# A change to a kernel

A Trainium2 kernel in Tile for eight cores. Each change is traced through the code before it is run; then its result is given, and at the end why.

## The inputs

From the reference program:

~~~python
D_MODEL = 1024
BATCH = 1
SEQ = 1024
DEPTH = 1
CHUNK = 64
EPS = 1e-6
CONV_CH = D_MODEL
CONV_WIDTH = 31
SGU_CH = D_MODEL
SGU_GROUPS = 8
SGU_GROUP_CH = SGU_CH // SGU_GROUPS
SGU_BLOCK = 128
IN_WIDTH = 2 * CONV_CH + 2 * SGU_CH + 2 * D_MODEL
PEER_HEADS = 8
PEER_N_KEYS = 128
PEER_N_EXPERTS = PEER_N_KEYS * PEER_N_KEYS
PEER_TOPK = 16
PEER_D_KEY = 256
PEER_D_HALF = PEER_D_KEY // 2
PEER_TOKEN_BLOCK = 128
kernel_name = "hybrid_conv_sgu_peer_adaln_block"
_drawn_inputs = setup_float32
def setup_float32(seed: int = 0) -> dict:
    key = jax.random.key(0)
    ks = jax.random.split(key, 24)
    f32 = jnp.float32
    L, D = DEPTH, D_MODEL
    def nrm(k, shape, scale):
        return jax.random.normal(k, shape, f32) * scale
    return {
        "x": nrm(ks[0], (BATCH, SEQ, D), 1.0),
        "c": nrm(ks[1], (BATCH, D), 1.0),
        "w_ada": nrm(ks[2], (L, D, 6 * D), 0.5 * D ** -0.5),
        "b_ada": nrm(ks[3], (L, 6 * D), 0.01),
        "g_norm1": 1.0 + nrm(ks[4], (L, D), 0.02),
        "w_in": nrm(ks[5], (L, D, IN_WIDTH), D ** -0.5),
        "conv_dw_w": nrm(ks[6], (L, CONV_WIDTH, CONV_CH), CONV_WIDTH ** -0.5),
        "conv_dw_b": nrm(ks[7], (L, CONV_CH), 0.01),
        "conv_ln_g": 1.0 + nrm(ks[8], (L, CONV_CH), 0.02),
        "conv_ln_b": nrm(ks[9], (L, CONV_CH), 0.01),
        "w_conv_out": nrm(ks[10], (L, CONV_CH, D), CONV_CH ** -0.5),
        "sgu_ln_g": 1.0 + nrm(ks[11], (L, SGU_CH), 0.02),
        "sgu_ln_b": nrm(ks[12], (L, SGU_CH), 0.01),
        "w_spatial": nrm(ks[13], (L, SGU_GROUPS, SGU_BLOCK, SGU_BLOCK), SGU_BLOCK ** -0.5),
        "b_spatial": 1.0 + nrm(ks[14], (L, SGU_GROUPS, SGU_BLOCK), 0.02),
        "w_sgu_out": nrm(ks[15], (L, SGU_CH, D), SGU_CH ** -0.5),
        "w_out": nrm(ks[16], (L, D, D), D ** -0.5),
        "g_norm2": 1.0 + nrm(ks[17], (L, D), 0.02),
        "w_query": nrm(ks[18], (L, D, PEER_HEADS * PEER_D_KEY), D ** -0.5),
        "sub_keys": nrm(ks[19], (L, PEER_HEADS, 2, PEER_N_KEYS, PEER_D_HALF), PEER_D_HALF ** -0.5),
        "expert_u": nrm(ks[20], (L, PEER_N_EXPERTS, D), D ** -0.5),
        "expert_v": nrm(ks[21], (L, PEER_N_EXPERTS, D), 1.0),
        "g_final": 1.0 + nrm(ks[22], (D,), 0.02),
    }
def setup_float32(seed=0):
    import zlib
    import numpy as np
    out = dict(_drawn_inputs(seed))
    spreads = {}
    factors = {'g_norm1': 3.98,
     'conv_dw_b': 64.0,
     'conv_ln_g': 200.0,
     'conv_ln_b': 200.0,
     'sgu_ln_g': 99.017,
     'sgu_ln_b': 200.0,
     'b_spatial': 85.835,
     'g_final': 22.046,
     'g_norm2': 46.895}
    for name, (base, spread) in spreads.items():
        noise = np.random.default_rng([zlib.crc32(name.encode()), seed]).standard_normal(out[name].shape)
        drawn = base * np.exp(spread * noise) if base else spread * noise
        out[name] = jnp.asarray(drawn.astype(out[name].dtype))
    for name, factor in factors.items():
        out[name] = (out[name] * factor).astype(out[name].dtype)
    return out
def setup_inputs():
    return {k: jnp.asarray(v).astype(jnp.bfloat16) for k, v in setup_float32(0).items()}
~~~

## The kernel

This version passes the check below. Parts that the changes do not touch are left out, as marked.

~~~python
from concourse import mybir
import concourse.bass as bass
from concourse.masks import make_identity
from concourse.kernels.custom_comms.mesh import tile_mesh_einops_device
BF = mybir.dt.bfloat16
F32 = mybir.dt.float32
U32 = mybir.dt.uint32
ALU = mybir.AluOpType
ACT = mybir.ActivationFunctionType
AX = mybir.AxisListType
EIGHT = ("core_a", "core_b", "hbm")
GROUPS = [list(range(8))]
EPS = 1e-6
DVE_TAPS = 17
ND = 96
NS = 32
STEPS = 32
PT = 48
GT = 7
GS = 10
SPANS = ((0, 48, 64), (48, 32, 0), (80, 16, 64), (96, 32, 32))
def input_shard_spec():
    return {
        "conv_dw_w": (None, None, EIGHT),
        "conv_dw_b": (None, EIGHT),
    }
def kernel(tc, ins, outs):
    nc = tc.nc
    V, S, T = nc.vector, nc.scalar, nc.tensor
    pid = nc.sync.partition_id()
    def a2a(out, in_, pattern):
        tile_mesh_einops_device(tc, out, in_, rearrange=pattern, replica_groups=GROUPS)
    def gather(out, in_, pattern):
        tile_mesh_einops_device(tc, out, in_, repeat=pattern, replica_groups=GROUPS)
    with tc.sbuf_pool(name="sb", bufs=1) as pool, tc.psum_pool(name="ps", bufs=1) as pp, \
            tc.manual_schedule(engines={mybir.EngineType.PE, mybir.EngineType.SP, mybir.EngineType.DVE, mybir.EngineType.Activation, mybir.EngineType.Pool}):
        def t2(shape, dtype=BF, name="t2"):
            return pool.tile(shape, dtype, name=name, tag="t2k", bufs=8)
        def t4(shape, dtype=F32, name="t4"):
            return pool.tile(shape, dtype, name=name, tag="t4k", bufs=4)
        def mm(shape, dtype=F32, name="mm"):
            return pp.tile(shape, dtype, name=name, tag="mm", bufs=6)
        def sm(shape, dtype=F32, name="sm"):
            return pp.tile(shape, dtype, name=name, tag="sm", bufs=2)
        def keep(shape, dtype, name):
            return pool.tile(shape, dtype, name=name)
# ... lines 47 to 59 left out
        def rsqrt(out, in_, scale=1.0):
            n, f = out.shape
            V.tensor_scalar(out=out, in0=in_, scalar1=scale, scalar2=EPS, op0=ALU.mult, op1=ALU.add)
            nc.gpsimd.tensor_tensor(out=out, in0=out, in1=mhalf[0:n, 0:f], op=ALU.pow)
        epsb = keep([128, 1], F32, "epsb")
        nc.gpsimd.memset(epsb[:], EPS)
        def rsqrt_act(out, in_):
            S.activation(out=out, in_=in_, func=ACT.Sqrt, bias=epsb[0:out.shape[0], :])
            V.reciprocal(out, out)
# ... lines 69 to 72 left out
        DEP = mybir.DependencyInfo(mybir.DependencyClass.Sync, mybir.DependencyReason.DATA)
        def load(out, in_, after=None):
            d = nc.sync.dma_start(out=out, in_=in_)
            if after is not None:
                tc.add_manual_dep(d.ins, after.ins.name, DEP, reason="keep the exchange's path free")
            if len(issued) >= 4:
                tc.add_manual_dep(d.ins, issued[-4].ins.name, DEP, reason="pace the loads")
            issued.append(d)
        def rows(eng, tile_, dst, ap, n):
            eng.dma_start(out=tile_[dst:dst + n, :], in_=ap.rearrange("o (r c) -> (o r) c", c=128))
        rows(nc.sync, cr, 0, ins["c"][:, :], 8)
        rows(S, br, 0, ins["g_norm1"][:, :], 8)
        xt = pool.tile([128, 8, 1024], BF, name="xt", tag="s16a")
        wada = pool.tile([128, 8, 768], BF, name="wada", tag="wada")
        wav = ins["w_ada"][0].rearrange("(k p) c -> p k c", p=128)
        win = pool.tile([128, 6, 8, 128], BF, name="win", tag="gr0")
        wiv = ins["w_in"][0].rearrange("(k p) (s g c) -> p s k g c", p=128, s=6, g=8)
        def load_x(i, eng_load):
            eng_load(xt[:, i, :], ins["x"][0, i * 128:(i + 1) * 128, :])
        def load_win(s_, eng_load):
            eng_load(win[:, s_], wiv[:, s_, :, bass.ds(pid, 1), :].rearrange("p k o c -> p k (o c)"))
        def plain(o, i):
            nc.sync.dma_start(out=o, in_=i)
# ... lines 96 to 106 left out
        UT = pool.tile([128, 8, 2048], BF, name="UT", tag="s32u")
        sgu = pool.tile([128, 8, 1024], BF, name="sgu", tag="s32q")
# ... lines 109 to 116 left out
        S.activation(out=th[:], in_=cv[:], func=ACT.Tanh, scale=0.5)
# ... lines 118 to 124 left out
        def stats(i, act):
            junk = UT[:, i, 0:1024]
            if act:
                S.activation(out=junk, in_=xt[:, i, :], func=ACT.Square, accum_out=ssq[:, i:i + 1])
            else:
                V.scalar_tensor_tensor(out=junk, in0=xt[:, i, :], scalar=1.0, in1=xt[:, i, :],
                                       op0=ALU.mult, op1=ALU.mult, accum_out=ssq[:, i:i + 1])
        def diag(qt):
            cl = slice(2 * qt, 2 * qt + 2)
            nc.gpsimd.tensor_scalar(out=rr[:, cl], in0=ssq[:, cl], scalar1=1.0 / 1024, scalar2=EPS, op0=ALU.mult, op1=ALU.add)
            nc.gpsimd.tensor_tensor(out=rr[:, cl], in0=rr[:, cl], in1=mhalf[:, 0:2], op=ALU.pow)
            for i in (2 * qt, 2 * qt + 1):
                nc.gpsimd.tensor_scalar(out=dr[:, i, :], in0=ident[:], scalar1=rr[:, i:i + 1], scalar2=None, op0=ALU.mult)
        nT = pool.tile([128, 8, 1024], BF, name="nT", tag="s16b")
        def xhat_mm(qt):
            res = []
            for h in range(4):
                ps = mm([128, 2, 256], name="xps")
                for k in (0, 1):
                    for i in range(2):
                        T.matmul(ps[:, k, i * 128:(i + 1) * 128], lhsT=xt[:, 2 * qt + i, (2 * h + k) * 128:(2 * h + k + 1) * 128],
                                 rhs=dr[:, 2 * qt + i, :], start=True, stop=True)
                res.append(ps)
            return res
        def xhat_out(qt, pss):
            for k in (0, 2, 1, 3, 4, 6, 5, 7):
                dst = nT[:, k, qt * 256:(qt + 1) * 256]
                ps = pss[k // 2][:, k % 2, :]
                if k // 2 % 2 == 0:
                    S.activation(out=dst, in_=ps, func=ACT.Identity, scale=sc1[:, k:k + 1], bias=modT[:, k:k + 1])
                else:
                    V.tensor_scalar(out=dst, in0=ps, scalar1=sc1[:, k:k + 1], scalar2=modT[:, k:k + 1],
                                    op0=ALU.mult, op1=ALU.add)
        modT = keep([128, 48], F32, "modT")
        modb = keep([128, 6], F32, "modb")
        def modulation(j0, nj):
            mps = sm([128, nj, 2], name="mps")
            for j in range(nj):
                for k in range(8):
                    T.matmul(mps[:, j, :], lhsT=wada[:, k, (j0 + j) * 128:(j0 + j + 1) * 128], rhs=c2[:, k, :],
                             start=(k == 0), stop=(k == 7))
            return mps
        def modulation_out(mps, j0, nj):
            ml = keep([128, nj], F32, "modl%d" % j0)
            V.tensor_reduce(out=ml[:], in_=mps[:], axis=AX.X, op=ALU.add)
            V.tensor_tensor(out=modb[:, j0:j0 + nj], in0=ml[:], in1=vc[:, 8 + j0:8 + j0 + nj], op=ALU.add)
        def modulation_send(j0, nj):
            gather(modT[:, 8 * j0:8 * (j0 + nj)].rearrange("p (r j) -> p r j", r=8), modb[:, j0:j0 + nj], "R p j -> S p R j")
        stats(0, True)
        stats(1, False)
        diag(0)
# ... lines 176 to 184 left out
        modulation_send(0, 2)
        load_win(1, load)
        load_x(5, load)
        load_win(0, load)
        load_x(6, load)
        load_x(7, load)
        stats(2, True)
        stats(3, False)
        diag(1)
        load(wada[:, :, 256:768], wav[:, :, bass.ds(pid * 512 + 2048, 512)])
        for s_ in (3, 2):
            load_win(s_, load)
        rows(nc.sync, vr, 32, ins["conv_ln_g"][:, :], 8)
        rows(nc.sync, vr, 40, ins["conv_ln_b"][:, :], 8)
        rows(nc.sync, vr, 48, ins["g_norm2"][:, :], 8)
        nc.sync.dma_start(out=vr[56:64, :], in_=ins["g_final"].rearrange("(r c) -> r c", c=128))
        load(wsr[:], ins["w_spatial"][0].rearrange("g i j -> i g j"))
        load(gB, ins["sgu_ln_g"][0:1, :].partition_broadcast(128))
        load(bB, ins["sgu_ln_b"][0:1, :].partition_broadcast(128))
        load(bsB, ins["b_spatial"].rearrange("o g i -> o (g i)").partition_broadcast(128))
        load(xo, ins["x"][0, bass.ds(pid * 128, 128), :])
        for s_ in (4, 5):
            load_win(s_, load)
        uring = pool.tile([128, 6, 1024], BF, name="uring", tag="wada")
        uraw = []
        euv = ins["expert_u"].rearrange("o (r i p) d -> (o r) i p d", r=8, p=128)
        def load_u(n):
            for i in range(len(uraw), min(len(uraw) + n, done_u[0] + 6, 16)):
                u_ = uring[:, i % 6, :]
                load(u_, euv[bass.ds(pid, 1), i].rearrange("o p d -> (o p) d"))
                uraw.append(u_)
        done_u = [0]
        def u_transposes(n, pick=lambda i: True, hold=False, get=None, between=()):
            between = list(between)
            held = []
            for i in range(done_u[0], min(done_u[0] + n, 16)):
                load_u(i + 1 - len(uraw) if i >= len(uraw) else 0)
                ps = (get or sm)([128, 8, 128], BF, name="ups")
                for k in range(8):
                    if between:
                        between.pop(0)()
                    T.transpose(ps[:, k, :], uraw[i][:, k * 128:(k + 1) * 128], ident[:])
                held.append((i, ps, pick(i)))
                if not hold:
                    u_out(held)
                    held = []
                done_u[0] += 1
            return held
        def u_out(held):
            for i, ps, act in held:
                if act:
                    S.activation(out=UT[:, :, i * 128:(i + 1) * 128], in_=ps[:], func=ACT.Copy)
                else:
                    V.tensor_copy(UT[:, :, i * 128:(i + 1) * 128], ps[:])
        wcs = pool.tile([128, 2, 8, 1024], BF, name="wcs", tag="s32w")
# ... lines 240 to 244 left out
        sc2 = keep([128, 8], F32, "sc2")
        zp = t4([128, 30 + 1024], BF, name="zp")
        V.memset(zp[:, 0:30], 0.0)
        def pT(s_, hf):
            ps = mm([128, 512], name="pps")
            for k in range(8):
                T.matmul(ps[:], lhsT=win[:, s_, k, :], rhs=nT[:, k, hf * 512:(hf + 1) * 512], start=(k == 0), stop=(k == 7))
            return ps
        def pq(s_, qt):
            ps = mm([128, 256], name="pq")
            for k in range(8):
                T.matmul(ps[:], lhsT=win[:, s_, k, :], rhs=nT[:, k, qt * 256:(qt + 1) * 256], start=(k == 0), stop=(k == 7))
            return ps
        def zgate(qt):
            pg = pq(1, qt)
            return pg
        def ztanh(pg):
            tg = t2([128, 256], F32, name="tg")
            S.activation(out=tg[:], in_=pg[:], func=ACT.Tanh, scale=0.5)
            return tg
        def zval(qt, tg):
            pv = pq(0, qt)
            V.scalar_tensor_tensor(out=zp[:, 30 + qt * 256:30 + (qt + 1) * 256], in0=tg[:], scalar=1.0, in1=pv[:],
                                   op0=ALU.add, op1=ALU.mult)
        acc = t4([128, 1024], F32, name="acc")
        first = 31 - DVE_TAPS
        def dve_taps(pairs):
            for hf, k in pairs:
                ah = acc[:, hf * 512:(hf + 1) * 512]
                src = zp[:, k + hf * 512:k + hf * 512 + 512]
                if k == first:
                    V.tensor_scalar(out=ah, in0=src, scalar1=dwh[:, k:k + 1], scalar2=dwb, op0=ALU.mult, op1=ALU.add)
                else:
                    V.scalar_tensor_tensor(out=ah, in0=src, scalar=dwh[:, k:k + 1], in1=ah, op0=ALU.mult, op1=ALU.add)
        xhat_out(0, early)
        def warm_up(n):
            spin = mm([128, 128], name="spin")
            for i in range(n):
                T.matmul(spin[:], lhsT=zero[:], rhs=ident[:], start=True, stop=True)
        warm_up(14)
        pg0 = zgate(0)
        early = xhat_mm(1)
        stats(4, True)
        tg0 = ztanh(pg0)
        stats(5, False)
# ... lines 290 to 292 left out
        pg1 = zgate(1)
        stats(6, True)
        stats(7, False)
        diag(3)
# ... lines 297 to 309 left out
        for q in range(8):
            load(wcs[:, 1, q:q + 1], wsv[:, q:q + 1])
        for q in range(8):
            load(wcs[:, 0, q:q + 1], wcv[:, q:q + 1])
        early = xhat_mm(3)
        pg2 = zgate(2)
# ... lines 316 to 337 left out
        S.activation(out=vt[:, 32:64], in_=vps2[:], func=ACT.Copy)
        nc.gpsimd.memset(wsr[0:64, :, 64:128], 0.0)
        vrx = t2([128, 8, 128], name="vrx")
        a2a(vrx[:], vs[:], "R p S f -> S p R f")
        us = t2([128, 8, 128], name="us")
        for hf in range(2):
            ps = pT(2, hf)
            S.activation(out=us[:].rearrange("p a b -> p (a b)")[:, hf * 512:(hf + 1) * 512], in_=ps[:], func=ACT.Copy)
        ur = t2([128, 8, 128], name="ur")
        a2a(ur[:], us[:], "R p S f -> S p R f")
        def conv_mm(hf):
            ps = mm([128, 512], name="cps")
            for k in range(first):
                T.matmul(ps[:], lhsT=dg[:, k, :], rhs=zp[:, k + hf * 512:k + hf * 512 + 512], start=(k == 0), stop=(k == first - 1))
            return ps
        zs = t2([128, 8, 128], name="zs")
        def conv_out(hf, ps):
            V.tensor_tensor(out=zs[:].rearrange("p a b -> p (a b)")[:, hf * 512:(hf + 1) * 512], in0=ps[:],
                            in1=acc[:, hf * 512:(hf + 1) * 512], op=ALU.add)
# ... lines 357 to 377 left out
        for g in range(8):
            T.transpose(wps[:, g, :], wsr[:, g, :], ident[:])
        wsT = t2([128, 8, 128], name="wsT")
        S.activation(out=wsT[:], in_=wps[:], func=ACT.Copy)
        xps = sm([128, 8, 128], BF, name="xops")
        for k in range(8):
            T.transpose(xps[:, k, :], xo[:, k * 128:(k + 1) * 128], ident[:])
        xoT = t2([128, 8, 128], name="xoT")
        S.activation(out=xoT[:], in_=xps[:], func=ACT.Copy)
        c1 = conv_mm(1)
        dve_taps(h1[len(h0):])
        conv_out(1, c1)
        V.tensor_scalar(out=g1h[:], in0=modT[:, 16:24], scalar1=0.5, scalar2=None, op0=ALU.mult)
        V.scalar_tensor_tensor(out=sc2[:], in0=modT[:, 32:40], scalar=1.0, in1=gn2, op0=ALU.add, op1=ALU.mult)
        zr = t2([128, 8, 128], name="zr")
        wo = pool.tile([128, 8, 1024], BF, name="wo", tag="s16a")
        wov = ins["w_out"][0].rearrange("(k p) c -> p k c", p=128)
        gs_ = pool.tile([128, 8, 2, 128], BF, name="gs_", tag="t4k", bufs=4)
        for s_ in (4, 5):
            for hf in range(2):
                ps = pT(s_, hf)
                S.activation(out=gs_[:, 4 * hf:4 * hf + 4, s_ - 4, :], in_=ps[:].rearrange("p (a b) -> p a b", a=4),
                             func=ACT.Tanh, scale=0.5)
            if s_ == 4:
                for q in range(8):
                    load(wo[:, q:q + 1], wov[:, q:q + 1])
        gr = pool.tile([128, 8, 2, 128], BF, name="gr", tag="t4k", bufs=4)
        a2a(zr[:], zs[:], "R p S f -> S p R f")
        a2a(gr[:].rearrange("p r s f -> p r (s f)"), gs_[:].rearrange("p r s f -> p r (s f)"), "R p S f -> S p R f")
        identf = keep([128, 128], F32, "identf")
        V.tensor_copy(identf[:], ident[:])
        gt = t2([128, 8, 128], name="gt")
        for q in range(2):
            ps = mm([128, 4, 128], name="mixps")
            for i in range(4):
                g = 4 * q + i
                T.matmul(ps[:, i, :], lhsT=vl[:, g * 128:(g + 1) * 128], rhs=wsT[:, g, :], start=True, stop=True)
            mx = t2([128, 4, 128], name="mx")
            V.tensor_tensor(out=mx[:], in0=ps[:], in1=bsB.rearrange("p (g i) -> p g i", g=8)[:, 4 * q:4 * q + 4, :], op=ALU.add)
            got_gt = V.tensor_tensor(out=gt[:, 4 * q:4 * q + 4, :], in0=mx[:], in1=ur[:, 4 * q:4 * q + 4, :], op=ALU.mult)
        u_transposes(2)
        held = u_transposes(1, hold=True)
        zq = t2([128, 8, 128], name="zq")
        S.activation(out=zq[:, 0:4, :], in_=zr[:, 0:4, :], func=ACT.Square)
        V.tensor_tensor(out=zq[:, 4:8, :], in0=zr[:, 4:8, :], in1=zr[:, 4:8, :], op=ALU.mult)
        u_out(held)
        S.activation(out=warm[:], in_=mhalf[:, 0:1], func=ACT.Silu)
        skr = t4([128, 16, 128], BF, name="skr")
        load(skr[:], ins["sub_keys"][0].rearrange("h p k d -> k (h p) d"), after=got_gt)
        load_u(3)
        wq = pool.tile([128, 8, 2048], BF, name="wq", tag="s32q")
        wqv = ins["w_query"][0].rearrange("(k p) c -> p k c", p=128)
        for q in range(3):
            load(wq[:, q], wqv[:, q])
        sps = mm([128, 2], name="sps")
        for k in range(8):
            T.matmul(sps[:, 0:1], lhsT=zr[:, k, :], rhs=ones[:, 0:1], start=(k == 0), stop=(k == 7))
        for k in range(8):
            T.matmul(sps[:, 1:2], lhsT=zq[:, k, :], rhs=ones[:, 0:1], start=(k == 0), stop=(k == 7))
        mu = keep([128, 2], F32, "mu")
        V.tensor_copy(mu[:], sps[:])
        var = keep([128, 1], F32, "var")
        V.scalar_tensor_tensor(out=var[:], in0=mu[:, 0:1], scalar=mu[:, 0:1], in1=mu[:, 1:2], op0=ALU.mult, op1=ALU.subtract)
        V.tensor_scalar(out=var[:], in0=var[:], scalar1=0.0, scalar2=None, op0=ALU.min)
        rs = keep([128, 1], F32, "rs")
        rsqrt(rs[:], var[:], -1.0)
        dz = t2([128, 2, 128], F32, name="dz")
        V.tensor_scalar(out=dz[:, 0, :], in0=identf[:], scalar1=mu[:, 0:1], scalar2=rs[:], op0=ALU.mult, op1=ALU.mult)
        S.activation(out=dz[:, 1, :], in_=identf[:], func=ACT.Copy, scale=rs[:])
        mb = t4([128, 8, 128], F32, name="mb")
        def proj(q, w, src):
            ps = mm([128, 4, 128], name="prj")
            for i in range(4):
                for k in range(8):
                    T.matmul(ps[:, i, :], lhsT=w[:, k, (4 * q + i) * 128:(4 * q + i + 1) * 128], rhs=src[:, k, :],
                             start=(k == 0), stop=(k == 7))
            return ps
        pb = [proj(0, wcs[:, 1], gt)]
        bps = mm([128, 2, 128], name="bps")
        T.matmul(bps[:], lhsT=onef[:], rhs=dz[:], start=True, stop=True)
        pb.append(proj(1, wcs[:, 1], gt))
        held = u_transposes(2, lambda i: False, hold=True)
        load_u(2)
        for q in range(3, 6):
            load(wq[:, q], wqv[:, q])
        zh = t4([128, 8, 128], F32, name="zh")
        z2 = t2([128, 8, 128], name="z2")
        for q in range(4):
            kk = slice(2 * q, 2 * q + 2)
            V.tensor_tensor(out=zh[:, kk, :], in0=zr[:, kk, :], in1=bps[:, 1:2, :].to_broadcast([128, 2, 128]), op=ALU.mult)
            V.tensor_tensor(out=zh[:, kk, :], in0=zh[:, kk, :], in1=bps[:, 0:1, :].to_broadcast([128, 2, 128]), op=ALU.subtract)
            for k in (2 * q, 2 * q + 1):
                S.activation(out=z2[:, k, :], in_=zh[:, k, :], func=ACT.Silu, scale=lng[:, k:k + 1], bias=lnb[:, k:k + 1])
        for q in range(2):
            V.scalar_tensor_tensor(out=mb[:, 4 * q:4 * q + 4, :], in0=gr[:, 4 * q:4 * q + 4, 1, :], scalar=1.0, in1=pb[q][:],
                                   op0=ALU.add, op1=ALU.mult)
        u_out(held)
        S.activation(out=warm[:], in_=onef[:, 0:1], func=ACT.Sqrt)
        mg = t2([128, 8, 128], name="mg")
        for q in range(2):
            ps = proj(q, wcs[:, 0], z2)
            tm = t2([128, 4, 128], F32, name="tm")
            V.scalar_tensor_tensor(out=tm[:], in0=gr[:, 4 * q:4 * q + 4, 0, :], scalar=1.0, in1=ps[:], op0=ALU.add, op1=ALU.mult)
            V.tensor_tensor(out=mg[:, 4 * q:4 * q + 4, :], in0=tm[:], in1=mb[:, 4 * q:4 * q + 4, :], op=ALU.add)
        skT = t4([128, 16, 128], BF, name="skT")
        for q in range(2):
            ps = sm([128, 8, 128], BF, name="skps")
            for i in range(8):
                T.transpose(ps[:, i, :], skr[:, 8 * q + i, :], ident[:])
            if q:
                V.tensor_copy(skT[:, 8:16, :], ps[:])
            else:
                S.activation(out=skT[:, 0:8, :], in_=ps[:], func=ACT.Copy)
        u_transposes(2, lambda i: i % 2 == 0)
        load_u(6)
        for q in range(6, 8):
            load(wq[:, q], wqv[:, q])
        hT = keep([128, 8, 128], F32, "hT")
        hq = t2([128, 8, 128], name="hq")
        for q in range(2):
            ps = proj(q, wo[:], mg)
            for i in range(4):
                k = 4 * q + i
                V.scalar_tensor_tensor(out=hT[:, k, :], in0=ps[:, i, :], scalar=g1h[:, k:k + 1], in1=xoT[:, k, :],
                                       op0=ALU.mult, op1=ALU.add)
                if q:
                    S.activation(out=hq[:, k, :], in_=hT[:, k, :], func=ACT.Square)
            if not q:
                S.activation(out=hq[:, 0:4, :], in_=hT[:, 0:4, :], func=ACT.Square)
        held = u_transposes(2, lambda i: i % 2 == 0, hold=True)
        warm_up(6)
        rps = mm([128, 1], name="rps")
        for k in range(8):
            T.matmul(rps[:], lhsT=hq[:, k, :], rhs=ones[:, 0:1], start=(k == 0), stop=(k == 7))
        warm_up(7)
        r2 = keep([128, 1], F32, "r2")
        rsqrt_act(r2[:], rps[:])
        S.activation(out=warm[:], in_=mhalf[:, 0:1], func=ACT.Gelu_apprx_tanh)
        more = u_transposes(1, hold=True, get=mm)
        warm_up(6)
        dn = t2([128, 128], F32, name="dn")
        V.tensor_scalar(out=dn[:], in0=identf[:], scalar1=r2[:], scalar2=None, op0=ALU.mult)
        nps = mm([128, 128], name="nps")
        T.matmul(nps[:], lhsT=onef[:], rhs=dn[:], start=True, stop=True)
        more += u_transposes(1, lambda i: False, hold=True, get=mm)
        warm_up(7)
        n2f = t4([128, 8, 128], F32, name="n2f")
        n2 = t2([128, 8, 128], name="n2")
        for q in range(4):
            kk = slice(2 * q, 2 * q + 2)
            V.tensor_tensor(out=n2f[:, kk, :], in0=hT[:, kk, :], in1=nps[:].unsqueeze(1).to_broadcast([128, 2, 128]), op=ALU.mult)
            for k in (2 * q, 2 * q + 1):
                if k not in (3, 5, 7):
                    S.activation(out=n2[:, k, :], in_=n2f[:, k, :], func=ACT.Identity, scale=sc2[:, k:k + 1], bias=modT[:, 24 + k:25 + k])
                else:
                    V.tensor_scalar(out=n2[:, k, :], in0=n2f[:, k, :], scalar1=sc2[:, k:k + 1], scalar2=modT[:, 24 + k:25 + k],
                                    op0=ALU.mult, op1=ALU.add)
        n2a = pool.tile([128, 8, 8, ND], BF, name="n2a", tag="s16b")
# ... lines 536 to 538 left out
        key = pool.tile([128, 16, 128], U32, name="key", tag="s16a")
        keyf = key[:].bitcast(F32)
        def scores(q, qT):
            ss = mm([128, 4, 128], name="scps")
            for i in range(4):
                T.matmul(ss[:, i, :], lhsT=qT[:, i, :], rhs=skT[:, 4 * q + i, :], start=True, stop=True)
            V.scalar_tensor_tensor(out=key[:, 4 * q:4 * q + 4, :], in0=ss[:].bitcast(U32), scalar=0xFFFFFF80,
                                   in1=jiota[:].unsqueeze(1).to_broadcast([128, 4, 128]),
# ... lines 547 to 554 left out
        topk = pool.tile([128, 2400], U32, name="topk", tag="gr0")
        used = [0]
        def carve(a, b, dtype):
            n = a * b
            ap = topk[:, used[0]:used[0] + n]
            used[0] += n
            if dtype != U32:
                ap = ap.bitcast(dtype)
            return ap.rearrange("p (a b) -> p a b", a=a)
        tv = carve(16, 16, F32)
        pend = None
        for q in range(4):
            ps = mm([128, 4, 128], name="qps")
            if q == 0:
                load_u(6)
                more += u_transposes(1, lambda i: False, hold=True, get=mm, between=[
                    lambda k=k, ps=ps: T.matmul(ps[:, 0, :], lhsT=wq[:, k, 0:128], rhs=n2[:, k, :], start=(k == 0), stop=(k == 7))
                    for k in range(8)])
                u_out(held)
                u_out(more)
            for i in range(1 if q == 0 else 0, 4):
                c = 4 * q + i
                for k in range(8):
                    T.matmul(ps[:, i, :], lhsT=wq[:, k, c * 128:(c + 1) * 128], rhs=n2[:, k, :], start=(k == 0), stop=(k == 7))
            if pend is not None:
                scores(q - 1, pend)
            qT = t2([128, 4, 128], name="qT")
            S.activation(out=qT[:], in_=ps[:], func=ACT.Copy)
            pend = qT
        Vt = pool.tile([128, 16, 1024], BF, name="Vt", tag="s32q")
        vv = ins["expert_v"].rearrange("o (r i p) d -> p (o r) i d", r=8, p=128)
        for q in range(8):
            load(Vt[:, 2 * q:2 * q + 2, :], vv[:, bass.ds(pid, 1), 2 * q:2 * q + 2, :].rearrange("p o i d -> p (o i) d"))
        ga_ = pool.tile([128, 16384], BF, name="ga_", tag="s32w")
        ga = ga_[:, 0:16 * 8 * ND].rearrange("p (i r t) -> p i r t", i=16, r=8)
        def phase_a(st):
            i, th_ = divmod(st, 2)
            ps = mm([128, 4, ND], name="aps")
            for k in range(8):
                T.matmul(ps[:], lhsT=UT[:, k, i * 128:(i + 1) * 128], rhs=n2a[:, 4 * th_:4 * th_ + 4, k, 0:ND],
                         start=(k == 0), stop=(k == 7))
            S.activation(out=ga[:, i, 4 * th_:4 * th_ + 4, :], in_=ps[:], func=ACT.Gelu_apprx_tanh)
        u_transposes(1)
        scores(3, pend)
        u_transposes(1)
        phase_a(0)
        n2r = t2([128, 8, 128], name="n2r")
        for st in range(1, GT):
            phase_a(st)
            if st < 3:
                u_transposes(1)
            if st in (2, 3):
                ps = mm([128, 4, 128], name="nrp")
                for i in range(4):
                    T.matmul(ps[:, i, :], lhsT=n2x[:, 4 * (st - 2) + i].rearrange("p j t -> p (j t)"), rhs=ident[:], start=True, stop=True)
                S.activation(out=n2r[:, 4 * (st - 2):4 * (st - 2) + 4, :], in_=ps[:], func=ACT.Copy)
        tvu = tv.bitcast(U32)
# ... lines 612 to 621 left out
        def candidates(out, first_, second, op):
            off = 0
            for a, nb in ((0, 16), (1, 8), (2, 5), (3, 4), (4, 3)):
                V.tensor_tensor(out=out[:, :, off:off + nb], in0=first_[:, :, a:a + 1].to_broadcast([128, 8, nb]),
                                in1=second[:, :, 0:nb], op=op)
                off += nb
            for a in (5, 6, 7):
                V.tensor_tensor(out=out[:, :, off:off + 2], in0=first_[:, :, a:a + 1].to_broadcast([128, 8, 2]),
                                in1=second[:, :, 0:2], op=op)
                off += 2
            V.tensor_tensor(out=out[:, :, off:off + 8], in0=first_[:, :, 8:16],
                            in1=second[:, :, 0:1].to_broadcast([128, 8, 8]), op=op)
# ... lines 634 to 659 left out
        S.activation(out=ex, in_=d2.bitcast(F32), func=ACT.Exp, bias=1.0)
# ... lines 661 to 674 left out
        iot = t2([128, 128, 8], name="iot")
        nc.gpsimd.iota(iot[:], pattern=[[1, 128], [0, 8]], base=0, channel_multiplier=0, allow_small_or_imprecise_dtypes=True)
        for st in range(GT, GS):
            phase_a(st)
        tps = sm([128, 3, 128], BF, name="tps")
        for i in range(3):
            T.transpose(tps[:, i, :], trio[:, i, :], ident[:])
        triT = keep([128, 3, 128], BF, "triT")
        sxp = mm([128, 3, STEPS], name="sxp")
        for j in range(4):
            T.matmul(sxp[:], lhsT=pick[:, j, :], rhs=trio[:].rearrange("p r (s j) -> p r s j", j=4)[:, :, :, j],
                     start=(j == 0), stop=(j == 3))
        sx = keep([128, 3, STEPS], F32, "sx")
        V.tensor_copy(sx[:], sxp[:])
        sidx = keep([128, STEPS], U32, "sidx")
        V.scalar_tensor_tensor(out=sidx[:], in0=sx[:, 0, :], scalar=128.0, in1=sx[:, 1, :], op0=ALU.mult, op1=ALU.add)
        V.tensor_copy(triT[:], tps[:])
        gt_early = pool.tile([128, 8192], BF, name="gt_early", tag="gr0")
        chunk_span = [p for p in range(3) for _ in range(SPANS[p][1] // 8)]
        def gate_view(ap, p):
            return ap.rearrange("p (r i t) -> p r i t", r=8, i=16)
        Gr = [gate_view(gt_early[:, 0:6144], 0), gate_view(ga_[:, 16 * 8 * ND:], 1), gate_view(gt_early[:, 6144:], 2)]
        Gsend = []
        gv = pool.tile([128, 8, 1024], BF, name="gv", tag="s16a")
        def send_g(p, dst):
            a2a(dst.rearrange("p r i t -> p r (i t)"), Gsend[p].rearrange("p (s i) t -> p s (i t)", s=8), "R p S f -> S p R f")
        def one_hots(ch):
            t0 = ch * 8
            oa = t2([128, 128, 8], name="oa")
            ob = t2([128, 128, 8], name="ob")
            def bc(r):
                return triT[:, r, t0:t0 + 8].unsqueeze(1).to_broadcast([128, 128, 8])
            V.tensor_tensor(out=oa[:], in0=iot[:], in1=bc(0), op=ALU.is_equal)
            V.tensor_tensor(out=ob[:], in0=iot[:], in1=bc(1), op=ALU.is_equal)
            V.tensor_tensor(out=ob[:], in0=ob[:], in1=bc(2), op=ALU.mult)
            return oa, ob
        def gate_chunk(ch, oa, ob):
            p = chunk_span[ch]
            t0, n, _ = SPANS[p]
            c0 = ch - t0 // 8
            if c0 == 0:
                if p == 0:
                    gw = pool.tile([128, 128, n], BF, name="gw", tag="wada")
                    Gsend.append(gw[:])
                else:
                    Gsend.append(gv[:, 4 * p - 4:4 * p - 4 + n // 8, :].rearrange("p a b -> p (a b)").rearrange("p (j t) -> p j t", t=n))
            for q in range(2):
                ps = mm([128, 4, 128], name="gps")
                for t in range(4):
                    T.matmul(ps[:, t, :], lhsT=ob[:, :, q * 4 + t], rhs=oa[:, :, q * 4 + t], start=True, stop=True)
                l0 = c0 * 8 + q * 4
                S.activation(out=Gsend[p][:, :, l0:l0 + 4], in_=ps[:].rearrange("p t j -> p j t"), func=ACT.Copy)
            if c0 == n // 8 - 1:
                send_g(p, Gr[p])
        def gate_mult(p, i):
            t0, n, _ = SPANS[p]
            V.tensor_tensor(out=ga[:, i, :, t0:t0 + n], in0=ga[:, i, :, t0:t0 + n],
                            in1=Gr[p][:, :, i, :], op=ALU.mult)
        def fetch(dst, table, st):
            nc.gpsimd.indirect_dma_start(out=dst, out_offset=None, in_=ins[table][0],
                                         in_offset=bass.IndirectOffsetOnAxis(ap=sidx[:, st:st + 1], axis=0))
        urows, nxt = {}, [0, 0, 0]
        dots = keep([128, STEPS], F32, "dots")
        hs = keep([128, STEPS], F32, "hs")
        hsel = keep([128, STEPS, NS], BF, "hsel")
        def fetch_u(n):
            for st in range(nxt[0], min(nxt[0] + n, STEPS)):
                if st % 2 == 0:
                    t_ = t4([128, 2, 1024], BF, name="urow")
                    urows[st], urows[st + 1] = t_[:, 0], t_[:, 1]
                fetch(urows[st], "expert_u", st)
                nxt[0] += 1
        hdone = [0]
        def dot(n, by_dve=False):
            for st in range(nxt[1], min(nxt[1] + n, STEPS)):
                r_ = urows.pop(st)
                if by_dve:
                    V.scalar_tensor_tensor(out=r_, in0=r_, scalar=1.0, in1=n2r[:].rearrange("p k c -> p (k c)"),
                                           op0=ALU.mult, op1=ALU.mult, accum_out=dots[:, st:st + 1])
                else:
                    V.tensor_tensor(out=r_, in0=r_, in1=n2r[:].rearrange("p k c -> p (k c)"), op=ALU.mult)
                    S.activation(out=r_, in_=r_, func=ACT.Copy, accum_out=dots[:, st:st + 1])
                nxt[1] += 1
                if st % 2:
                    fetch_u(2)
                if st % 4 == 1:
                    weigh(st // 4)
        def weigh(groups):
            if groups > hdone[0]:
                g = slice(4 * hdone[0], 4 * groups)
                n = g.stop - g.start
                hdone[0] = groups
                S.activation(out=hs[:, g], in_=dots[:, g], func=ACT.Gelu_apprx_tanh)
                V.tensor_tensor(out=hs[:, g], in0=hs[:, g], in1=sx[:, 2, g], op=ALU.mult)
                V.tensor_tensor(out=hsel[:, g, :], in0=sel[:].unsqueeze(1).to_broadcast([128, n, NS]),
                                in1=hs[:, g].unsqueeze(2).to_broadcast([128, n, NS]), op=ALU.mult)
        def vslot(st):
            return vslots[st % 24]
        def fetch_v(n):
            for st in range(nxt[2], min(nxt[2] + n, STEPS)):
                fetch(vslot(st), "expert_v", st)
                nxt[2] += 1
        NCH = ND // 8
        fetch_u(8)
        oh = {}
        for ch in range(2):
            oh[ch] = one_hots(ch)
        vslots = []
        chunk_at = {GS + 2 + ch * 20 // 12: ch for ch in range(NCH)}
        mults = list(range(16))
        for st in range(GS, 32):
            phase_a(st)
            if st in chunk_at:
                ch = chunk_at[st]
                gate_chunk(ch, *oh.pop(ch))
                if ch + 2 < NCH:
                    oh[ch + 2] = one_hots(ch + 2)
                if ch == 5:
                    vbuf2 = pool.tile([128, 6, 1024], BF, name="vbuf2", tag="wada")
                    vslots += [vbuf2[:, i, :] for i in range(6)] + [gv[:, i, :] for i in (6, 7)]
                if ch == 9:
                    vslots += [gv[:, i, :] for i in range(4)]
                if ch == 11:
                    vslots += [gv[:, i, :] for i in (4, 5)]
            if st >= GS + 2 and st % 7:
                dot(1, st % 3 == 0)
            if st > 21:
                fetch_v(1)
            if st > 19:
                while mults and mults[0] <= st // 2 - 2 and len(mults) > 2 * (31 - st):
                    gate_mult(0, mults.pop(0))
        for i in mults:
            gate_mult(0, i)
        post = pool.tile([128, 16384], BF, name="post", tag="s32u")
        vslots += [post[:, 6144 + i * 1024:7168 + i * 1024] for i in range(10)]
        yx = sm([128, 8, NS], name="yx")
        def sparse_v(c):
            if c == 0:
                T.matmul(yx[:], lhsT=zero[:], rhs=Vt[:, 0, 0:8 * NS], start=True, stop=False, skip_group_check=True)
            for st in range(4 * c, 4 * c + 4):
                for k in range(8):
                    T.matmul(yx[:, k, :], lhsT=vslot(st)[:, k * 128:(k + 1) * 128], rhs=hsel[:, st, :],
                             start=False, stop=(st == STEPS - 1), skip_group_check=True)
        fin_state = {}
        fin_all = pool.tile([128, 1024], BF, name="fin_all")
        fa_all = pool.tile([128, 8, 1024], BF, name="fa_all", tag="s16b")
        def ysend(p, k0, nk):
            t0, n, _ = SPANS[p]
            o = t0 * 64 + k0 * 8 * n
            return post[:, o:o + nk * 8 * n].rearrange("p (s k t) -> p s k t", s=8, k=nk)
        def exchange(p, k0, nk):
            n = SPANS[p][1]
            yr = t4([128, 2048], BF, name="yr")[:, 0:8 * nk * n].rearrange("p (r k t) -> p r k t", r=8, k=nk)
            a2a(yr.rearrange("p r k t -> p r (k t)"), ysend(p, k0, nk).rearrange("p s k t -> p s (k t)"), "R p S f -> S p R f")
            return yr
        def residual(p, src, k0, nk):
            t0, n, _ = SPANS[p]
            ks = slice(k0, k0 + nk)
            bc = [128, nk, n]
            if p not in fin_state:
                fin_state[p] = (pool.tile([128, 8, PT], BF, name="hg", bufs=2)[:, :, 0:n], pool.tile([128, 8, PT], BF, name="fq", bufs=2)[:, :, 0:n])
            hg, fq = fin_state[p]
            xs = t2([128, 512], F32, name="xs")[:, 0:nk * n].rearrange("p (k t) -> p k t", k=nk)
            got = None
            if p < 3:
                got = V.tensor_reduce(out=xs, in_=src.rearrange("p r k t -> p k t r"), axis=AX.X, op=ALU.add)
                src = xs
            V.tensor_tensor(out=xs, in0=src, in1=modT[:, 40 + k0:40 + k0 + nk].unsqueeze(2).to_broadcast(bc), op=ALU.mult)
            V.tensor_tensor(out=xs, in0=xs, in1=hT[:, ks, t0:t0 + n], op=ALU.add)
            S.activation(out=fq[:, ks, :], in_=xs, func=ACT.Square)
            V.tensor_tensor(out=hg[:, ks, :], in0=xs, in1=gfin[:, ks].unsqueeze(2).to_broadcast(bc), op=ALU.mult)
            return got
        def norm(p):
            hg, fq = fin_state[p]
            n = SPANS[p][1]
            fps = mm([n, 1], name="fps")
            for k in range(8):
                T.matmul(fps[:], lhsT=fq[:, k, :], rhs=ones[:, 0:1], start=(k == 0), stop=(k == 7))
            fr = pool.tile([PT, 1], F32, name="fr", bufs=2)[0:n]
            rsqrt_act(fr, fps[:])
            oa_, ob_ = mm([n, 5, 128], BF, name="ops_"), mm([n, 3, 128], BF, name="ops_")
            for k in range(8):
                T.transpose(oa_[:, k, :] if k < 5 else ob_[:, k - 5, :], hg[:, k, :], ident[:])
            fin_state[p] = (oa_, ob_, fr)
        def finish(p):
            oa_, ob_, fr = fin_state[p]
            t0, n, base = SPANS[p]
            fin, fa = fin_all[base:base + n], fa_all[base:base + n]
            V.tensor_scalar(out=fin[:, 0:640], in0=oa_[:].rearrange("p k d -> p (k d)"), scalar1=fr, scalar2=None, op0=ALU.mult)
            S.activation(out=fin[:, 640:1024], in_=ob_[:].rearrange("p k d -> p (k d)"), func=ACT.Copy, scale=fr)
            gather(fa, fin, "R p f -> S p R f")
        def store(p, after=None):
            t0, n, base = SPANS[p]
            d = nc.sync.dma_start(out=outs[0][0].rearrange("(r t) d -> t r d", r=8)[t0:t0 + n], in_=fa_all[base:base + n])
            if after is not None:
                tc.add_manual_dep(d.ins, after.ins.name, DEP, reason="keep the exchange's path free")
        def v_step(p, k, nk):
            t0, n, _ = SPANS[p]
            ps = mm([128, 8, n], name="yps")
            for i in range(16):
                T.matmul(ps[:], lhsT=Vt[:, i, k * 128:(k + 1) * 128], rhs=ga[:, i, :, t0:t0 + n], start=(i == 0), stop=(i == 15))
            S.activation(out=ysend(p, k // nk * nk, nk)[:, :, k % nk, :], in_=ps[:], func=ACT.Copy)
            if p < 2:
                gate_mult(p + 1, 2 * k)
                gate_mult(p + 1, 2 * k + 1)
        for k in range(8):
            v_step(0, k, 4)
            dot(2, k % 2 == 0)
            fetch_v(1 if k < 4 else 2)
            if k in (3, 5, 7):
                sparse_v((k - 3) // 2)
            if k == 4:
                residual(0, exchange(0, 0, 4), 0, 4)
        weigh(STEPS // 4)
        S.activation(out=warm[:], in_=onef[:, 0:1], func=ACT.Sqrt)
        fetch_v(2)
        for k in range(8):
            v_step(1, k, 4)
            if k == 0:
                yr = exchange(0, 4, 4)
            if k in (0, 2, 3, 5, 6):
                sparse_v((0, 2, 3, 5, 6).index(k) + 3)
            fetch_v((2, 2, 2, 2, 2, 2, 2, 2)[k])
            if k == 1:
                residual(0, yr, 4, 4)
            if k == 4:
                norm(0)
                finish(0)
                store(0)
                yr = exchange(1, 0, 4)
        residual(3, yx[:], 0, 8)
        residual(1, yr, 0, 4)
        yr = exchange(1, 4, 4)
        for k in range(8):
            v_step(2, k, 4)
            if k == 0:
                norm(3)
                finish(3)
                store(3)
                residual(1, yr, 4, 4)
            if k == 3:
                yr = exchange(2, 0, 4)
            if k == 4:
                norm(1)
                finish(1)
                residual(2, yr, 0, 4)
        yr = exchange(2, 4, 4)
        got = residual(2, yr, 4, 4)
        store(1, got)
        norm(2)
# ... lines 925 to 927 left out
~~~

## The check

Each version is built for the chip and then run in the instruction-level simulator with its race detector on. The run must end, and the outputs must be finite and agree with the reference within bounds. A version can fail by a data race, a semaphore race, a deadlock, NaN or inf, wrong values, a read of memory that it has not written, or a refusal by the build. The simulator fills memory that was never written with NaN and refuses most reads of bytes that still belong to an earlier tile. Tile gives a tile its slot at its first write; tiles of one tag take their slots in the order in which the code first writes them, while other ready work may be reordered; a deadlock over slots is found when the kernel is built. The race detector takes semaphore waits and drains, with what follows from them, as order. Queue order serves between TensorE's matmuls and transposes, except in the row-tile case below; on another engine it does not order a compute instruction's write after an earlier compute instruction's read, whatever the distance. It also counts as data races, when nothing orders them, two engines on one PSUM bank and 32-partition quadrant, reads included; two matmuls from different row tiles of one tiling mode into one bank and quadrant; and two Pool instructions in which different Q7 cores both read or both write the same 16 partitions, the cores being counted from each operand's start partition. A wait on an engine's compute instruction covers its earlier compute instructions. Most reads of SBUF or PSUM bytes last written under another tensor's name are refused, padding included.

## Change 1, to the kernel above

~~~diff
--- before.py
+++ after.py
@@ -11,7 +11,7 @@
 EIGHT = ("core_a", "core_b", "hbm")
 GROUPS = [list(range(8))]
 EPS = 1e-6
-DVE_TAPS = 17
+DVE_TAPS = 15
 ND = 96
 NS = 32
 STEPS = 32
@@ -393,17 +393,16 @@
         wo = pool.tile([128, 8, 1024], BF, name="wo", tag="s16a")
         wov = ins["w_out"][0].rearrange("(k p) c -> p k c", p=128)
         gs_ = pool.tile([128, 8, 2, 128], BF, name="gs_", tag="t4k", bufs=4)
-        for s_ in (4, 5):
+        def gates(s_):
             for hf in range(2):
                 ps = pT(s_, hf)
                 S.activation(out=gs_[:, 4 * hf:4 * hf + 4, s_ - 4, :], in_=ps[:].rearrange("p (a b) -> p a b", a=4),
                              func=ACT.Tanh, scale=0.5)
-            if s_ == 4:
-                for q in range(8):
-                    load(wo[:, q:q + 1], wov[:, q:q + 1])
+        gates(4)
+        for q in range(8):
+            load(wo[:, q:q + 1], wov[:, q:q + 1])
         gr = pool.tile([128, 8, 2, 128], BF, name="gr", tag="t4k", bufs=4)
         a2a(zr[:], zs[:], "R p S f -> S p R f")
-        a2a(gr[:].rearrange("p r s f -> p r (s f)"), gs_[:].rearrange("p r s f -> p r (s f)"), "R p S f -> S p R f")
         identf = keep([128, 128], F32, "identf")
         V.tensor_copy(identf[:], ident[:])
         gt = t2([128, 8, 128], name="gt")
@@ -415,12 +414,11 @@
             mx = t2([128, 4, 128], name="mx")
             V.tensor_tensor(out=mx[:], in0=ps[:], in1=bsB.rearrange("p (g i) -> p g i", g=8)[:, 4 * q:4 * q + 4, :], op=ALU.add)
             got_gt = V.tensor_tensor(out=gt[:, 4 * q:4 * q + 4, :], in0=mx[:], in1=ur[:, 4 * q:4 * q + 4, :], op=ALU.mult)
-        u_transposes(2)
-        held = u_transposes(1, hold=True)
+        gates(5)
+        a2a(gr[:].rearrange("p r s f -> p r (s f)"), gs_[:].rearrange("p r s f -> p r (s f)"), "R p S f -> S p R f")
         zq = t2([128, 8, 128], name="zq")
         S.activation(out=zq[:, 0:4, :], in_=zr[:, 0:4, :], func=ACT.Square)
         V.tensor_tensor(out=zq[:, 4:8, :], in0=zr[:, 4:8, :], in1=zr[:, 4:8, :], op=ALU.mult)
-        u_out(held)
         S.activation(out=warm[:], in_=mhalf[:, 0:1], func=ACT.Silu)
         skr = t4([128, 16, 128], BF, name="skr")
         load(skr[:], ins["sub_keys"][0].rearrange("h p k d -> k (h p) d"), after=got_gt)
@@ -434,6 +432,7 @@
             T.matmul(sps[:, 0:1], lhsT=zr[:, k, :], rhs=ones[:, 0:1], start=(k == 0), stop=(k == 7))
         for k in range(8):
             T.matmul(sps[:, 1:2], lhsT=zq[:, k, :], rhs=ones[:, 0:1], start=(k == 0), stop=(k == 7))
+        held = u_transposes(2, hold=True)
         mu = keep([128, 2], F32, "mu")
         V.tensor_copy(mu[:], sps[:])
         var = keep([128, 1], F32, "var")
@@ -444,6 +443,7 @@
         dz = t2([128, 2, 128], F32, name="dz")
         V.tensor_scalar(out=dz[:, 0, :], in0=identf[:], scalar1=mu[:, 0:1], scalar2=rs[:], op0=ALU.mult, op1=ALU.mult)
         S.activation(out=dz[:, 1, :], in_=identf[:], func=ACT.Copy, scale=rs[:])
+        u_out(held)
         mb = t4([128, 8, 128], F32, name="mb")
         def proj(q, w, src):
             ps = mm([128, 4, 128], name="prj")
@@ -453,6 +453,7 @@
                              start=(k == 0), stop=(k == 7))
             return ps
         pb = [proj(0, wcs[:, 1], gt)]
+        u_transposes(1)
         bps = mm([128, 2, 128], name="bps")
         T.matmul(bps[:], lhsT=onef[:], rhs=dz[:], start=True, stop=True)
         pb.append(proj(1, wcs[:, 1], gt))
@@ -514,7 +515,7 @@
         rsqrt_act(r2[:], rps[:])
         S.activation(out=warm[:], in_=mhalf[:, 0:1], func=ACT.Gelu_apprx_tanh)
         more = u_transposes(1, hold=True, get=mm)
-        warm_up(6)
+        warm_up(3)
         dn = t2([128, 128], F32, name="dn")
         V.tensor_scalar(out=dn[:], in0=identf[:], scalar1=r2[:], scalar2=None, op0=ALU.mult)
         nps = mm([128, 128], name="nps")
@@ -757,7 +758,7 @@
                 nxt[1] += 1
                 if st % 2:
                     fetch_u(2)
-                if st % 4 == 1:
+                if st % 4 == 3:
                     weigh(st // 4)
         def weigh(groups):
             if groups > hdone[0]:
@@ -796,7 +797,7 @@
                     vslots += [gv[:, i, :] for i in range(4)]
                 if ch == 11:
                     vslots += [gv[:, i, :] for i in (4, 5)]
-            if st >= GS + 2 and st % 7:
+            if st >= GS + 2 and st not in (14, 21, 25, 27, 28):
                 dot(1, st % 3 == 0)
             if st > 21:
                 fetch_v(1)
@@ -823,8 +824,9 @@
             o = t0 * 64 + k0 * 8 * n
             return post[:, o:o + nk * 8 * n].rearrange("p (s k t) -> p s k t", s=8, k=nk)
         def exchange(p, k0, nk):
-            n = SPANS[p][1]
-            yr = t4([128, 2048], BF, name="yr")[:, 0:8 * nk * n].rearrange("p (r k t) -> p r k t", r=8, k=nk)
+            t0, n, _ = SPANS[p]
+            o = t0 * 64 + k0 * 8 * n
+            yr = gt_early[:, o:o + 8 * nk * n].rearrange("p (r k t) -> p r k t", r=8, k=nk)
             a2a(yr.rearrange("p r k t -> p r (k t)"), ysend(p, k0, nk).rearrange("p s k t -> p s (k t)"), "R p S f -> S p R f")
             return yr
         def residual(p, src, k0, nk):
@@ -879,7 +881,7 @@
                 gate_mult(p + 1, 2 * k + 1)
         for k in range(8):
             v_step(0, k, 4)
-            dot(2, k % 2 == 0)
+            dot(2 if k < 7 else STEPS, k % 2 == 0)
             fetch_v(1 if k < 4 else 2)
             if k in (3, 5, 7):
                 sparse_v((k - 3) // 2)
~~~

### Trace

1. Hunks, in order.
 - `DVE_TAPS` 17 to 15: `first = 31 - DVE_TAPS` becomes 16. It touches `acc`, `zp`, `dg`, `dwh` and the mm bank of `conv_mm`.
 - The gate loop becomes `gates(s_)`. `gates(4)` and the `wo` loads stay in place, while `gates(5)` and the `gr` exchange move behind `got_gt`. It touches `gs_`, `gr` (t4k), `win` and two mm tiles.
 - `u_transposes(2)` and the held one leave this place. `u_transposes(2, hold=True)` goes behind the `sps` matmuls, its `u_out` behind `dz`, and `u_transposes(1)` behind `pb[0]`. It touches tag sm, `uring` and `UT`.
 - `warm_up(6)` becomes `warm_up(3)`, in an mm tile.
 - `weigh` fires at `st % 4 == 3`. It touches `hs` and `hsel`.
 - The dot condition in the phase loop skips 14, 21, 25, 27, 28.
 - `exchange` receives into `gt_early` instead of a t4k tile.
 - The dot at k = 7 takes `STEPS`.

2. Taps. `conv_mm` runs `range(first)`, taps 0 to 15, with start at 0 and stop at 15. `dve_taps` begins when `k == first`, tap 16, with the `dwb` bias. The DVE pairs and the allocation of `dg` are left out. If the pairs and `dg` follow `first`, 16 and 15 taps make 31 and nothing is doubled. At 256 bytes per tap, 16 diagonals take 4096 bytes against 3584, a growth of 512 bytes. The printed lines use the symbol throughout, so no fault follows from them.

3. Gates. `gs_` gets its slot at the first write in `gates(4)`, hf 0, index `s_ - 4 = 0`. `gates(5)` writes index 1 later in the same tile. The exchange that reads both indices follows `gates(5)` in code, so both halves are written first. First writes in t4k still run `zp`, `acc`, `gs_`, `gr`, `skr`, `zh`, `mb`, since `gr` is received before the `skr` load.
 Can `skr` wait for ever? With four slots it needs `zp` or `acc`. Their last readers, `conv_mm(1)`, `dve_taps(h1[len(h0):])` and `conv_out(1, c1)`, stand above the gates on PE and DVE. The wait ends.
 `zh` needs another slot: the second of those two. `mb`, first written after `zh`, needs `gs_`, which the `gr` exchange frees above. `skT` follows the last read of `gr` in the `tm` loop.

4. Can the moved exchange form a cycle with `load(skr[:], ..., after=got_gt)`? `got_gt` needs `ur`, `wsT`, `vl` and `bsB`, none of which comes from `gr`. `gates(5)` needs PE to pass the `mixps` matmuls and ACT to pass the earlier copies, and both precede it. The next reader of `gr` is the `mb` operation, much later. All eight cores run the same order of collectives: `zr`, then `gr`. No edge points back.

5. PSUM tags. In the moved part, the mm tiles are two `mixps`, two of `gates(5)`, then `sps`, `pb[0]`, `bps`, `pb[1]`. Each of the first four is read by DVE or ACT before `sps` is written. At most `pb[0]`, `bps` and `pb[1]` with `sps` are alive: four of six.
 In sm, `wps` and `xps` are drained by ACT copies. The two held transposes then take both slots, 2 KiB or one bank each. Between `held = u_transposes(2, hold=True)` and `u_out(held)` stand `mu`, `var`, `rsqrt` and `dz`, none of which takes an sm tile. Then `u_transposes(1)` gets a freed slot and releases it at once, and the following hold of 2 waits only on ACT copies that are already earlier in the queue. No deadlock in sm.

6. Expert ring. Transposes 0, 1 are held, then 2, then 3 and 4 as before; totals are 2+1+2+2+2+1+1+1+1+1+1+1 = 16. `load_u(3)` now runs with `done_u[0] = 0`, bound `0 + 6`.
 If six were loaded by a left-out line, the range is empty, and `load_u(2)` at done = 5 loads 6 and 7. Then `load_u(6)` at done = 7 stops at 13, and the last one, at done = 11, reaches 16.
 If none were loaded, 0 to 2 load here, and `load_u(i + 1 - len(uraw))` loads 3 and 4 on demand. Either way index i is loaded before its transpose, and slot `i % 6` is rewritten only after transpose i - 6 is issued. `UT` columns are written by ACT under the same name as the earlier `junk`.

7. Dots. The loop has st 12 to 31, 20 trips, less five: 15 dots, 0 to 14. The k loop adds 2 for k = 0 to 6, reaching 29. At k = 7 `dot(STEPS, False)` runs range(29, 32). Rows: `fetch_u(8)` plus two per odd dot gives 8 + 2·14 = 36, capped at 32, before dot 29. So `urows.pop` finds 29, 30 and 31. The t4k ring now carries only `urow` pairs in this region, and pair n + 4 follows the dots of pair n.

8. `weigh`. At st = 3 `weigh(0)` fails `groups > hdone[0]`. At st = 7 `weigh(1)` covers columns 0 to 3, whose dots are done. At st = 15 `weigh(3)` covers 8 to 11, and at st = 31 `weigh(7)` covers 24 to 27. The call `weigh(STEPS // 4)` covers 28 to 31.
 Does `sparse_v` read unwritten `hsel`? `sparse_v(0)` at k = 3 and `sparse_v(1)` at k = 5 need dots 7 and 11, both done in the phase loop. `sparse_v(2)` at k = 7 needs dot 15, done at k = 0 (dots 15, 16). `sparse_v(3)` onward comes after the full `weigh`. All columns are written first.

9. `exchange` in `gt_early`. Offsets `t0 * 64 + k0 * 8 * n`, sizes `32 * n`: (0,0) 0–1536; (0,4) 1536–3072; (1,0) 3072–4096; (1,4) 4096–5120; (2,0) 5120–5632; (2,4) 5632–6144. All lie inside `Gr[0]`, 0–6144, and none reaches `Gr[2]` at 6144, which `gate_mult(2, ...)` still reads during `v_step(1, ...)`. The six regions are disjoint, so no `residual` read meets a later receive.
 The danger is a peer writing while DVE still reads `Gr[0]`. Every `gate_mult(0, i)` stands before the first `v_step`, in the loop or in `for i in mults`. The receive is a write to the same tile, so it is ordered after those reads; Tile's access tracking covers this as it did for the two slices received by `send_g`. Moreover the sender's data needs its own `v_step(0, ...)`. No later printed tile has tag gr0. Each region is fully written under the name `gt_early` before `tensor_reduce` reads it, and the views remain partition-first SBUF.

10. `warm_up(3)` only shortens a scratch matmul run into `spin`, whose result nobody uses. Operand kinds on every engine are as before: ACT and DVE drain PSUM, and Pool gets no PSUM operand, which fits the Trainium skill's PSUM page.

11. Weighing. No certain fault appears. The riskiest new access is the receive into `gt_early` over `Gr[0]`, closed by the `gate_mult(0, ...)` calls before `v_step(0, ...)` and by `o = t0 * 64 + k0 * 8 * n` ending at 6144. The remaining doubt is the left-out tap list and `dg`, which must follow `first`. The forecast is a pass.

Verdict before the run: it passes the check (chance of passing: 82 in 100).

### Result

The version passed the check.

## Why change 1 passed

A near version deadlocked:

~~~text
concourse.bass_interp.DeadlockException: Deadlock detected!
Tile yr_2626 (needed by I-2628, InstRemoteDMABroadcastHostgenTriggerAnt from custom_comms/mesh.py::135) is waiting for a slot of tag 't4k' of pool 'sb' (bufs=4); all of that tag's slots are held by urow_2474, urow_2507, urow_2543, urow_2609.
If the tiles on a line above must be live at the same time, raise bufs= for their tag or give some of them another tag.
Core 0, ins I-2629, InstRegisterAlu from custom_comms/mesh.py::135 deadlocked waiting for instruction I-2628, InstRemoteDMABroadcastHostgenTriggerAnt from custom_comms/mesh.py::135 to start in instruction I-2629
[cut]
~~~

From that version to this one:

~~~diff
--- before.py
+++ after.py
@@ -825,6 +825,7 @@
             return post[:, o:o + nk * 8 * n].rearrange("p (s k t) -> p s k t", s=8, k=nk)
         def exchange(p, k0, nk):
-            n = SPANS[p][1]
-            yr = t4([128, 2048], BF, name="yr")[:, 0:8 * nk * n].rearrange("p (r k t) -> p r k t", r=8, k=nk)
+            t0, n, _ = SPANS[p]
+            o = t0 * 64 + k0 * 8 * n
+            yr = gt_early[:, o:o + 8 * nk * n].rearrange("p (r k t) -> p r k t", r=8, k=nk)
             a2a(yr.rearrange("p r k t -> p r (k t)"), ysend(p, k0, nk).rearrange("p s k t -> p s (k t)"), "R p S f -> S p R f")
             return yr
~~~

The weak place is `exchange(0, 0, 4)` at k = 4 of the first `v_step` loop. The phase loop now does 15 dots (20 trips less five), and k = 0 to 4 add ten, so dots 0 to 24 are issued. `fetch_u` had fetched all 32 rows by dot 23. The `urow` pairs for 24–25, 26–27, 28–29 and 30–31 are then live and fill all four t4k slots.

The near version took `yr` from `t4(...)`. Its message shows `yr_2626` waiting for t4k, held by four `urow` tiles. Likely cycle: the first slot frees after dot 25, issued at k = 5 behind `residual(0, ...)`, whose `tensor_reduce` on Vector reads `yr`. The rule, from the message and the code: where `manual_schedule` fixes the engines' order, as here, a tile whose slot is freed only by work queued behind its own reader deadlocks.

The kernel before change 1 also used `t4`, but its `st % 7` skipped only 14, 21 and 28: 17 dots, then 27 at k = 4. Pair 24–25 was finished, three pairs were live, and one slot was free.

Here `yr = gt_early[:, o:o + 8 * nk * n]` needs no t4k slot. Its regions end at 6144, disjoint, over `Gr[0]`, whose readers, the `gate_mult(0, ...)` calls, precede `v_step(0, ...)`.

On a chip. No chip run of this version is shown, and a pass in the simulator leaves that open.

The trace in hindsight. The forecast was right. Step 9 decided it, on reuse of `Gr[0]`; its bounds recount correctly. Step 7 says the ring "now carries only `urow` pairs" and that pair n + 4 follows the dots of pair n; both are true, and together they close the slot risk for this version. It never counts the four pairs live at k = 4, which is what a `t4` tile for `yr` would have met.

Step 5 is false in "is read by DVE or ACT before `sps` is written": the first column's matmuls need only `zr`, `ones` and a free bank, so `sps` may be a fifth live tile, within six.

Step 9's remark that the sender needs its own `v_step(0)` does not order this core's reads. Steps 2 and 6 rest partly on left-out lines (`dg`, the tap list, earlier `load_u` calls); the pass settles both doubts for the simulator. Step 6's "written by ACT" holds for the moved transposes 0 to 2 but not for every column of `UT`: transposes 3 and 4, for example, take `lambda i: False` and are copied by `V.tensor_copy`.

To carry over. When a change alters how many ring tiles are consumed before another tile of the same tag is first written, count the live slots at that write, and check that the release is not queued behind that tile's reader.
